# A change to a kernel

A Trainium2 kernel in raw Bass for eight cores. Each change is traced through the code before it is run; then its result is given, and at the end why.

## The inputs

From the reference program:

~~~python
D_MODEL = 1024
BATCH = 2
SEQ = 8192
DEPTH = 1
CHUNK = 64
N_LEFT_CHUNKS = 8
BAND = (N_LEFT_CHUNKS + 1) * CHUNK
MIX_WIDTH = D_MODEL
CONV_WIDTH = MIX_WIDTH // 2
ATTN_WIDTH = MIX_WIDTH - CONV_WIDTH
HEAD_DIM = 64
N_HEADS = ATTN_WIDTH // HEAD_DIM
CONV_KERNEL = 31
MAX_REL = 128
D_FF = 2816
FFN_CONV_KERNEL = 3
IN_COLS = 2 * CONV_WIDTH + 3 * ATTN_WIDTH
EPS = 1e-6
NEG_INF = -1e30
kernel_name = "chunk_causal_conformer_hybrid_block"
def setup_inputs(seed: int = 0) -> dict:
    key = jax.random.key(seed)
    ks = jax.random.split(key, 20)
    L = DEPTH
    nrm = jax.random.normal
    f32 = jnp.float32
    return {
        "x": nrm(ks[0], (BATCH, SEQ, D_MODEL), f32),
        "norm_mix_pre": 1.0 + 0.05 * nrm(ks[1], (L, D_MODEL), f32),
        "w_in": nrm(ks[2], (L, D_MODEL, IN_COLS), f32) * D_MODEL ** -0.5,
        "conv_dw_w": nrm(ks[3], (L, CONV_KERNEL, CONV_WIDTH), f32) * CONV_KERNEL ** -0.5,
        "conv_dw_b": 0.01 * nrm(ks[4], (L, CONV_WIDTH), f32),
        "conv_ln_g": 1.0 + 0.05 * nrm(ks[5], (L, CONV_WIDTH), f32),
        "conv_ln_b": 0.01 * nrm(ks[6], (L, CONV_WIDTH), f32),
        "rel_bias": 0.5 * nrm(ks[7], (L, N_HEADS, 2 * MAX_REL + 1), f32),
        "w_out": nrm(ks[8], (L, MIX_WIDTH, D_MODEL), f32) * MIX_WIDTH ** -0.5,
        "norm_mix_post": 1.0 + 0.05 * nrm(ks[9], (L, D_MODEL), f32),
        "norm_ffn_pre": 1.0 + 0.05 * nrm(ks[10], (L, D_MODEL), f32),
        "w_up": nrm(ks[11], (L, D_MODEL, 2 * D_FF), f32) * D_MODEL ** -0.5,
        "ffn_dw_w": nrm(ks[12], (L, FFN_CONV_KERNEL, 2 * D_FF), f32) * FFN_CONV_KERNEL ** -0.5,
        "ffn_dw_b": 0.01 * nrm(ks[13], (L, 2 * D_FF), f32),
        "w_down": nrm(ks[14], (L, D_FF, D_MODEL), f32) * D_FF ** -0.5,
        "norm_ffn_post": 1.0 + 0.05 * nrm(ks[15], (L, D_MODEL), f32),
    }
~~~

## The kernel

This version passes the check below. Parts that the changes do not touch are left out, as marked.

~~~python
import itertools
import numpy as np
from contextlib import ExitStack
import concourse.bass as bass
import concourse.mybir as mybir
from concourse.bass_utils import run_bass_kernel_spmd
F32 = mybir.dt.float32
BF16 = mybir.dt.bfloat16
AF = mybir.ActivationFunctionType
ALU = mybir.AluOpType
D = 1024
NT = 21
# ... lines 13 to 18 left out
NO = 257
QL = 32
class Waiter:
# ... lines 22 to 24 left out
    def wait_ge(self, sem, n):
        if n > 0 and self.passed.get(sem.name, 0) < n:
            self.eng.wait_ge(sem, n)
            self.passed[sem.name] = n
def plan_projections():
    jobs, count, flip = [], {"act": 0, "dve": 0}, 0
    for g, kinds in ((0, "kkkkvvvv"), (1, "kkkkqqqqv"), (2, "kkkkqqqqvvvv")):
        seen = {"k": 0, "q": 0, "v": 0}
        for kind in kinds:
            copies = []
            for _ in range(2 if (g, kind) == (0, "k") else 1):
# ... lines 36 to 38 left out
                copies.append((eng, count[eng]))
            jobs.append((g, kind, seen[kind], copies))
            seen[kind] += 1
    return jobs, count, flip
# ... lines 43 to 49 stand in the diff
VALUES = ((0, 1), (2, 3), (4,), (5, 6, 7), (8, 9))
DVE_JOBS = (18, 20, 23, 25, 28, 30)
CENTERED = {0: [0], 1: [1], 4: [2], 6: [3], 9: [4], 11: [5], 14: [6], 16: [7]}
# ... lines 53 to 57 left out
def plan_attention(count):
# ... lines 59 to 64 left out
    for P in range(-1, NP):
        if P + 1 < len(jobs):
            n += 1
            c = job[P] = Copy(4 + n % 2, "dve" if P in DVE_JOBS else "act", jobs[P + 1])
# ... lines 69 to 107 stand in the diff
MIX = {}
for _kind, _what in GLU:
    if _kind in ("gate", "val"):
        BLOCK[_kind, _what] = len(BLOCK) + 1
    elif _kind == "mul":
        MIX[_what] = len(MIX) + 1
N_BLOCK, N_MIX = len(BLOCK), len(MIX)
# ... lines 115 to 118 left out
E_AT = {3: 0, 5: 1, 7: 2, 11: 3, 13: 4, 15: 5, 17: 6, 19: 7}
# ... lines 120 to 123 left out
def build_program():
    nc = bass.Bass("TRN2", target_bir_lowering=False)
    dr = lambda name, shape, dt=F32, kind="ExternalInput": nc.dram_tensor(name, shape, dt, kind=kind).ap()
    xw = dr("xw", [NT * 128, D])
    flag_d = dr("flag", [128, 1])
    w_glu_d = dr("w_glu", [128, 8 * 1024])
    w_qkv_d = dr("w_qkv", [D, 1536])
    w_out_d = dr("w_out", [D, D])
    w_up_d = dr("w_up", [D, 2 * DFF])
    w_down_d = dr("w_down", [DFF, D])
    gvec_d = dr("gvec", [4, D])
    wsh_d = dr("wsh", [128, 1280])
    mexp_d = dr("mexp", [128, 128])
# ... lines 137 to 143 stand in the diff
    scr1 = nc.dram_tensor("scr1", [4, 128, 8, NH], BF16).ap()
    scr2 = nc.dram_tensor("scr2", [4, 8, 128, NO], F32).ap()
    with ExitStack() as es:
        big = es.enter_context(nc.sbuf_tensor("big", [128, NB], F32))
        PS = es.enter_context(nc.psum_tensor("ps", [128, 8, 512], F32))
        sem = lambda name: es.enter_context(nc.semaphore(name))
        sems = lambda name, n: [sem("%s%d" % (name, i)) for i in range(n)]
        def view(off, shape, dt):
            n = int(np.prod(shape))
            nb = n * (4 if dt == F32 else 2)
            assert off % 4 == 0 and nb % 4 == 0 and off + nb <= NB * 4, (off, nb)
            ap = big[:, off // 4:(off + nb) // 4]
            if dt != F32:
                ap = ap.bitcast(dt)
            if len(shape) == 2:
                ap = ap.rearrange("p (a b) -> p a b", a=shape[0])
            elif len(shape) == 3:
                ap = ap.rearrange("p (a b c) -> p a b c", a=shape[0], b=shape[1])
            return ap
        ident_f = view(0, [128], F32)
        ident_b = view(512, [128], BF16)
        smat = view(768, [128], BF16)
        gbA = view(1024, [1024], F32)
        gbB = view(5120, [1024], F32)
        cvt = view(9216, [40], F32)
        fdw = view(9600, [44, 4], F32)
# ... lines 170 to 172 left out
        stat = view(10344, [448], F32)
        cols = [0]
        def newstats(n):
            i = cols[0]
            cols[0] += n
            assert cols[0] <= 448
            return [stat[:, i + k:i + k + 1] for k in range(n)]
# ... lines 180 to 190 stand in the diff
        qh = view(63744, [4, 32], BF16)
        pT_ring = [view(o, [2, 512], BF16) for o in (64000, 66048, 68096, 200832, 203648)]
        attn_tok = view(70144, [4, 512], BF16)
        T = [view(64000 + i * 5120, [20, 16, 8], BF16) for i in range(4)]
# ... lines 195 to 201 left out
        zst = [view(108160 + i * 8320, [8 * NO], F32) for i in range(4)]
        mean, var = [view(142080 + i * 1152, [NO], F32) for i in range(2)]
# ... lines 204 to 210 stand in the diff
        W_qkv = view(151680, [8, 1536], BF16)
        wsh = view(200832, [160, 8], BF16)
        mexp = view(203392, [16, 8], BF16)
        htok = view(203648, [512], BF16)
        pT_h = [view(204672 + i * 640, [10 * QL], BF16) for i in range(2)]
# ... lines 216 to 244 left out
        slot_of = lambda w: 12 if w == 0 else (w - 1) % 12
        psb = lambda b: PS[:, b, :]
# ... lines 247 to 249 left out
        def tile_dst(i):
            w = ORDER[i]
            g = group_of(w)
            j = w - GROUP0[g]
# ... lines 254 to 260 stand in the diff
        d_h1r, d_out, d_outl = sems("d_h1r", 2), sems("d_out", 2), sems("d_outl", 2)
        gain_mm, tr1, glu_mm, qkv_mm = sem("gain_mm"), sem("tr1"), sem("glu_mm"), sem("qkv_mm")
        hsc_mm, hav_mm, htr = sem("hsc_mm"), sem("hav_mm"), sem("htr")
        conv_mm, sums_mm, sc_mm, av_mm, job_mm = sem("conv_mm"), sem("sums_mm"), sem("sc_mm"), sem("av_mm"), sem("job_mm")
        wo_mm, tr2, up_mm, dn_mm = sem("wo_mm"), sem("tr2"), sem("up_mm"), sem("dn_mm")
        warmed, sq1, cp1, sig, cpa, expE = sem("warmed"), sem("sq1"), sem("cp1"), sem("sig"), sem("cpa"), sem("expE")
# ... lines 267 to 273 stand in the diff
        nh1_set, mean1, rstd1, vones, vflag, halved, affine = sem("nh1_set"), sem("mean1"), sem("rstd1"), sem("vones"), sem("vflag"), sem("halved"), sem("affine")
        mean2, rstd2, mean3, rstd3, mean4, rstd4, edge_s = sem("mean2"), sem("rstd2"), sem("mean3"), sem("rstd3"), sem("mean4"), sem("rstd4"), sem("edge_s")
# ... lines 276 to 281 left out
        of_copy = {"act": cpa, "dve": cpd}
# ... lines 283 to 312 left out
        for block in BLOCK:
# ... lines 314 to 321 left out
        def b_copy(n, x):
            g, kind, j, _ = seq_b[n - 1]
            if (g, kind) == (0, "k"):
                return (kT[:, j, 0:384], psb(job_bank[n])[:, 128:512]) if x else (kT[:, j, 12 * 128:13 * 128], psb(job_bank[n])[:, 0:128])
            dst, src = copy_parts((g, kind, j))
            return dst, src(job_bank[n])
        def pe_program():
            pe, at = nc.tensor, Waiter(nc.tensor)
            free = {}
            ring = [0]
            def take_bank():
                b = ring[0] % 6
                ring[0] += 1
                if b in free:
                    at.wait_ge(*free[b])
                return b
            def tile_transposes(i):
# ... lines 339 to 342 left out
                for k in range(8):
                    ins = pe.transpose(out=pt[:, k * 128:(k + 1) * 128], in_=ub[:, k * 128:(k + 1) * 128], identity=ident_b)
                ins.then_inc(tr1, 1)
            at.wait_ge(ones_set, 1)
            at.wait_ge(d_g0, 16)
            for h in range(2):
# ... lines 349 to 355 stand in the diff
                elif kind in ("gate", "val"):
                    g, c, h = what
                    lo, N = tokens(g, h)
                    wc = 2 * c + (kind == "val")
                    at.wait_ge(cp1, tiles_of[g] - 2 * (h == 0))
                    at.wait_ge(wg_cast, wc + 1)
                    b = take_bank()
                    for k in range(8):
                        ins = pe.matmul(psb(b)[:, :N], lhsT=W_glu[:, wc, k, :], rhs=uT[g][:, k, lo:lo + N], start=(k == 0), stop=(k == 7))
                    ins.then_inc(glu_mm, 1)
                    free[b] = (sig, MIX[what]) if kind == "gate" else (glu, MIX[what])
            at.wait_ge(d_wqkv, 128)
            made = {}
            for n, (g, kind, j, cs) in enumerate(seq_b, 1):
                at.wait_ge(cp1, tiles_of[g])
                b = take_bank()
                for k in range(8):
                    if kind == "v":
                        ins = pe.matmul(psb(b), lhsT=uT[g][:, k, j * 128:(j + 1) * 128], rhs=W_qkv[:, k, 1024:1536], start=(k == 0), stop=(k == 7))
                    else:
                        lo, N = (96, QL) if (g, kind) == (1, "q") else (0, 128 if g == 1 else 512)
                        col = j * 128 + (512 if kind == "k" else 0)
                        ins = pe.matmul(psb(b)[:, :N], lhsT=W_qkv[:, k, col:col + 128], rhs=uT[g][:, k, lo:lo + N], start=(k == 0), stop=(k == 7))
                ins.then_inc(qkv_mm, 1)
                eng, m = cs[-1]
                free[b] = made[(g, kind, j)] = (of_copy[eng], m)
                if n in HALO_SCORE:
# ... lines 383 to 403 stand in the diff
                            ins = pe.matmul(psb(b)[0:QL, hh * 65:hh * 65 + 65], lhsT=px[:, (hh * 5 + x) * QL:(hh * 5 + x + 1) * QL],
                                            rhs=V1[:, slot_of(4 - x), 2 * hp + hh, :], start=(hh == 0 and x == 0), stop=(hh == 1 and x == 4), skip_group_check=True)
                    ins.then_inc(hav_mm, 1)
                    free[b] = (hnorm, hp + 1)
            at.wait_ge(hnorm, 4)
            b = take_bank()
            assert b == HALO_OUT_BANK
            for c in range(4):
                ins = pe.transpose(out=psb16(b)[:, c * QL:(c + 1) * QL], in_=htok[0:QL, c * 128:(c + 1) * 128], identity=ident_b[0:QL, 0:QL])
            ins.then_inc(htr, 1)
            free[b] = (hcopy, 1)
            def channel_sums(u):
# ... lines 416 to 418 left out
                for j in range(2):
                    blk = 2 * u + j
                    for bank, src in ((6, cb_ring[u % 3]), (7, csq_ring[u % 3])):
                        ins = pe.matmul(psb(bank)[:, :NO], lhsT=smat, rhs=src[:, j, :], start=(blk == 0), stop=(blk == 31))
                ins.then_inc(sums_mm, 1)
            at.wait_ge(d_taps, 48)
            for u in range(16):
# ... lines 426 to 429 left out
                for j in range(2):
# ... lines 431 to 433 left out
                    for m in range(5):
                        ins = pe.matmul(PS[:, b, (m // 4):NO], lhsT=T[u // 2 % 4][:, (2 * u + j) % 4 * 5 + m, :, :].rearrange("p c r -> p (c r)"),
# ... lines 436 to 449 left out
            def job_block(c):
                g, kind, j = c.job
                take_gen(c)
                for k in range(8):
# ... lines 454 to 458 left out
                    ins = pe.matmul(psb(c.bank), lhsT=lhs, rhs=rhs, start=(k == 0), stop=(k == 7))
                ins.then_inc(job_mm, 1)
# ... lines 461 to 466 left out
            def score(s):
                g, hp, pk = STEPS[s]
                if s < 2:
                    at.wait_ge(csq, 32)
                kv_ready(g, "k", hp)
# ... lines 472 to 489 stand in the diff
                    at.wait_ge(vones, 2)
                if s == 0:
                    at.wait_ge(var_s, 2)
                if pk == 0:
                    at.wait_ge(onorm, s // 5)
                at.wait_ge(pmul, s + 1)
# ... lines 496 to 502 stand in the diff
                            x += 1
                ins.then_inc(av_mm, 1)
# ... lines 505 to 517 left out
            at.wait_ge(hcopy, 1)
            def out_tile(i):
                at.wait_ge(gmul2, i - 2)
                if i == 1:
                    at.wait_ge(cpd, count["dve"])
# ... lines 523 to 527 left out
                for half in range(2):
                    for k in range(8):
# ... lines 530 to 533 left out
                        ins = pe.matmul(psb(pair(i) + half)[0:m, :], lhsT=src, rhs=W_out[:, k, half * 512:(half + 1) * 512], start=(k == 0), stop=(k == 7))
                ins.then_inc(wo_mm, 1)
            def ffn_transposes(i):
# ... lines 537 to 542 left out
                for k in range(8):
                    ins = pe.transpose(out=pt[:, k * 128:k * 128 + m], in_=ub[:, k * 128:(k + 1) * 128], identity=ident_b[0:m, 0:m])
# ... lines 545 to 549 left out
            def up_block(si):
# ... lines 551 to 563 left out
                for k, v in [(k, v) for v in range(nv) for k in range(8)] if si < 2 else [(k, v) for k in range(8) for v in range(nv)]:
# ... lines 565 to 567 left out
                    ins = pe.matmul(pu[:, v, 0:mw], lhsT=wr[:, k, :], rhs=u2T[:, k, c0:c0 + mw], start=(k == 0), stop=(k == 7))
                ins.then_inc(up_mm, 1)
            def down_tile(tile):
# ... lines 571 to 576 left out
                for half, f in [(half, f) for f in range(22) for half in range(2)] if i == 0 else [(half, f) for half in range(2) for f in range(22)]:
# ... lines 578 to 581 left out
                    ins = pe.matmul(psb(b + half), lhsT=act_T[:, f, i * 128:(i + 1) * 128], rhs=W_down[:, f, half * 512:(half + 1) * 512],
# ... lines 583 to 592 left out
        def act_program():
# ... lines 594 to 601 left out
            def sigmoid(what):
                g, c, h = what
                N, n = tokens(g, h)[1], MIX[what]
                at.wait_ge(glu_mm, BLOCK["gate", what])
                at.wait_ge(glu, n - 2)
                act.activation(out=sigr[n % 2][:, :N], in_=psb(block_bank["gate", what])[:, :N], func=AF.Sigmoid).then_inc(sig, 1)
            act.dma_start(out=g_row, in_=gvec_d[0:1, :]).then_inc(d_g0, 16)
            act.dma_start(out=ident_f, in_=ident_d).then_inc(d_id, 16)
# ... lines 610 to 616 stand in the diff
                elif kind == "sig":
                    sigmoid(what)
                elif kind == "consts":
# ... lines 620 to 625 stand in the diff
                for x, (eng, m) in enumerate(cs):
                    if eng != "act":
# ... lines 628 to 630 left out
                        at.wait_ge(of_copy[cs[0][0]], cs[0][1])
                    dst, src = b_copy(n, x)
# ... lines 633 to 644 stand in the diff
                        at.wait_ge(hsc_mm, 2 * hp + hh + 1)
# ... lines 646 to 652 stand in the diff
                    at.wait_ge(sums_mm, u - 2)
                    act.activation(out=csq_ring[u % 3][:, j, :], in_=PS[:, 2 * (u % 3) + j, 0:NO], func=AF.Square,
                                   bias=cvt[:, 2 * u + j:2 * u + j + 1]).then_inc(csq, 1)
            at.wait_ge(sums_mm, 16)
            act.mul(out=mean, in_=psb(6)[:, :NO], mul=1.0 / 512).then_inc(lnst, 1)
# ... lines 658 to 660 left out
            act.activation(out=var, in_=var, func=AF.Exp, scale=-0.5).then_inc(lnst, 1)
# ... lines 662 to 667 left out
            def exp_step(s):
                at.wait_ge(sc_mm, s + 1)
                at.wait_ge(av_mm, s - 4)
                act.activation(out=pT_ring[s % 5], in_=PS[:, 2 * (s % 2):2 * (s % 2) + 2, :], func=AF.Exp, scale=0.125).then_inc(pexp, 1)
# ... lines 672 to 735 left out
            for si, (H, j, iv) in enumerate(SEQ):
# ... lines 737 to 754 left out
                act.activation(out=ta[:, m0:1026].rearrange("p (v m) -> p v m", v=nv), in_=pu, func=AF.Identity, scale=fdw[:, cbk, 2:3],
                               bias=fdw[:, cbk, 3:4]).then_inc(ta_s, 1)
# ... lines 757 to 770 left out
        def dve_program():
# ... lines 772 to 790 left out
            for kind, what in GLU:
                if kind == "norm":
                    normalise1(what)
                elif kind == "cast":
# ... lines 795 to 798 left out
            def build_T(k):
# ... lines 800 to 804 left out
                dve.tensor_tensor(out=T[k % 4], in0=wsh[:, k * 20:(k + 1) * 20, :].unsqueeze(2).to_broadcast([128, 20, 16, 8]),
                                  in1=mexp.unsqueeze(1).to_broadcast([128, 20, 16, 8]), op=ALU.mult).then_inc(T_set, 1)
            at.wait_ge(u1, NT)
            at.wait_ge(glu, N_MIX)
            for n, (g, kind, j, cs) in enumerate(seq_b, 1):
                for x, (eng, m) in enumerate(cs):
# ... lines 811 to 814 left out
                        at.wait_ge(of_copy[cs[0][0]], cs[0][1])
                    dst, src = b_copy(n, x)
# ... lines 817 to 832 stand in the diff
                    at.wait_ge(hav_mm, hp + 1)
                    at.wait_ge(hnorm, hp)
                    dve.reciprocal(out=rdh[0:QL, :].unsqueeze(2), in_=ov[:, :, 64:65]).then_inc(hrec, 1)
                    at.wait_ge(hrec, hp + 1)
                    dve.tensor_tensor(out=htok[0:QL, 2 * hp * 64:(2 * hp + 2) * 64].rearrange("p (h d) -> p h d", h=2), in0=ov[:, :, 0:64],
# ... lines 838 to 844 stand in the diff
                b, c2 = 2 * (u % 3), cf[u // 4][:, 2 * u % 8:2 * u % 8 + 2, :]
                at.wait_ge(conv_mm, u + 1)
                dve.tensor_tensor(out=c2, in0=PS[:, b:b + 2, 0:NO], in1=cvt[:, 2 * u:2 * u + 2].unsqueeze(2).to_broadcast([128, 2, NO]), op=ALU.add).then_inc(cadd, 1)
# ... lines 848 to 853 left out
            dve.tensor_tensor(out=var, in0=mean, in1=mean, op=ALU.mult).then_inc(var_s, 1)
            at.wait_ge(var_s, 1)
            dve.scalar_tensor_tensor(out=var, in0=psb(7)[:, :NO], scalar=1.0 / 512, in1=var, op0=ALU.mult, op1=ALU.subtract).then_inc(var_s, 1)
# ... lines 857 to 861 left out
            def scale(q):
# ... lines 863 to 865 left out
                dve.tensor_tensor(out=z, in0=z, in1=var.unsqueeze(1).to_broadcast([128, 4, NO]), op=ALU.mult).then_inc(scaled, 1)
            def swish(i):
# ... lines 868 to 872 left out
                dve.scalar_tensor_tensor(out=cv, in0=th[:, 1:NO, :], scalar=1.0, in1=y[:, 1:NO, :], op0=ALU.add, op1=ALU.mult).then_inc(reord, 1)
                if q:
                    dve.scalar_tensor_tensor(out=conv_h[:, cc, :].unsqueeze(1), in0=th[:, 0:1, 2:4], scalar=1.0, in1=y[:, 0:1, 2:4], op0=ALU.add,
                                             op1=ALU.mult).then_inc(reord, 1)
            def copy_out(c):
# ... lines 878 to 881 left out
                dve.tensor_copy(out=dst, in_=src(c.bank)).then_inc(cpd, 1)
            def out_norm(s):
                g, hp, pk = STEPS[s]
                ov = PS[:, 6:8, 0:260].rearrange("p h (n d) -> p h n d", n=4)
                rd = rden.rearrange("p (h n) -> p h n", h=2).unsqueeze(3)
                n = 4 * (g - 2) + hp
# ... lines 888 to 890 left out
                at.wait_ge(orec, n + 1)
                at.wait_ge(d_at[hp], 64 * (g - 2))
# ... lines 893 to 899 stand in the diff
                if P in SWISH:
                    swish(SWISH[P])
                for q in CENTERED.get(P, ()):
                    center(q)
                for q in SCALED.get(P, ()):
                    scale(q)
# ... lines 906 to 914 stand in the diff
            def gain_mul(i):
                m = rows(i)
# ... lines 917 to 922 left out
                dve.tensor_tensor(out=two(h1r4[i % 4][0:m, :]), in0=PS[0:m, pair(i):pair(i) + 2, :], in1=two(gbB[0:m, :]), op=ALU.mult).then_inc(gmul2, 1)
            def add_x(i):
# ... lines 925 to 929 left out
                dve.scalar_tensor_tensor(out=h1, in0=h1, scalar=rs2[i][0:m, :], in1=xt4[i % 5][0:m, :], op0=ALU.mult, op1=ALU.add).then_inc(h1_s, 1)
            def normalise2(i):
# ... lines 932 to 934 left out
                dve.scalar_tensor_tensor(out=ub4[i % 3][0:m, :], in0=h1r4[i % 4][0:m, :], scalar=rs3[i][0:m, :], in1=gbA[0:m, :],
                                         op0=ALU.mult, op1=ALU.mult).then_inc(u2_s, 1)
# ... lines 937 to 982 left out
            oo, hr, hs = ot[1], h1f[1], [slice(0, 512), slice(512, 1024)]
            at.wait_ge(d_out[1], 16 * 7)
            at.wait_ge(oadd, 14)
            for h in range(2):
                at.wait_ge(sq4, 16 + h)
                dve.tensor_tensor(out=oo[:, hs[h]], in0=psb(down_bank(15) + h), in1=gbB[:, hs[h]], op=ALU.mult).then_inc(omul, 1)
            at.wait_ge(mean4, 16)
            dve.tensor_scalar(out=ms4[16], in0=ss4[16], scalar1=1.0 / D, scalar2=ms4[15], op0=ALU.mult, op1=ALU.add).then_inc(omul, 1)
# ... lines 991 to 993 left out
            for h in range(2):
                dve.scalar_tensor_tensor(out=oo[:, hs[h]], in0=oo[:, hs[h]], scalar=rs4[15], in1=hr[:, hs[h]], op0=ALU.mult, op1=ALU.add).then_inc(oadd, 1)
        def pool_program():
            pool, at = nc.gpsimd, Waiter(nc.gpsimd)
            def rstd(ss, ms, rs, squares, means, done, i, m=128):
                at.wait_ge(squares, i + 1)
                pool.tensor_scalar(out=ms[i][0:m, :], in0=ss[i][0:m, :], scalar1=1.0 / D, scalar2=EPS, op0=ALU.mult, op1=ALU.add).then_inc(means, 1)
                at.wait_ge(nh1_set, 1)
                at.wait_ge(means, i + 1)
# ... lines 1003 to 1009 stand in the diff
                elif kind == "taps":
# ... lines 1011 to 1029 stand in the diff
            at.wait_ge(halved, 1)
            for cc in range(4):
                at.wait_ge(d_zld[cc], 16)
                pool.tensor_scalar(out=zst[cc], in0=zst[cc], scalar1=half_ln[:, cc:cc + 1], scalar2=half_ln[:, 4 + cc:5 + cc], op0=ALU.mult, op1=ALU.add).then_inc(affine, 1)
# ... lines 1034 to 1076 left out
            pool.tensor_scalar(out=ms4[15], in0=ss4[15], scalar1=1.0 / D, scalar2=EPS, op0=ALU.mult, op1=ALU.add).then_inc(mean4, 1)
            at.wait_ge(omul, 18)
            pool.tensor_tensor(out=rs4[15], in0=ms4[16], in1=nh1, op=ALU.pow).then_inc(rstd4, 1)
        def sp_program():
            sp, at = nc.sync, Waiter(nc.sync)
            def load_x(i):
                w = ORDER[i]
                at.wait_ge(u1, i - 7)
                sp.dma_start(out=xring[i % 8], in_=xw[w * 128:(w + 1) * 128, :]).then_inc(d_x[i % 8], 16)
            def load_wg(i):
                sp.dma_start(out=wst[i], in_=w_glu_d[:, i * 1024:(i + 1) * 1024]).then_inc(d_wg[i], 16)
# ... lines 1088 to 1093 left out
            load_wg(6)
            load_wg(7)
# ... lines 1096 to 1108 stand in the diff
                g, c = 2 + q // 4, q % 4
                at.wait_ge(onorm, q + 1)
                for n in range(4):
                    sp.dma_start_transpose(out=attn_outT[:, c, 512 * (g - 2) + 128 * n:512 * (g - 2) + 128 * (n + 1)],
                                           in_=attn_tok[:, n, c * 128:(c + 1) * 128]).then_inc(d_at[c], 16)
            for P in range(NP):
# ... lines 1115 to 1118 left out
                if P in Z_STORE:
                    cc = Z_STORE[P]
                    at.wait_ge(scaled, 2 * cc + 2)
                    sp.dma_start(out=scr2[cc].rearrange("b q n -> q b n"), in_=cf[cc]).then_inc(d_zst[cc], 16)
                if P in Z_LOAD:
                    cc = Z_LOAD[P]
                    at.wait_ge(d_zst[cc], 16)
                    sp.dma_start(out=zst[cc].rearrange("p (r n) -> p r n", r=8), in_=scr2[cc].rearrange("b (c r) n -> (b c) r n", r=8)).then_inc(d_zld[cc], 16)
            def load_x2(i):
# ... lines 1128 to 1130 left out
                sp.dma_start(out=xt4[i % 5][0:m, :], in_=src).then_inc(d_xu[i % 5], 16)
# ... lines 1132 to 1145 left out
            for tile in range(16):
                at.wait_ge(oadd, tile - 1)
                at.wait_ge(d_h1w[(tile + 1) % 4], h1w_count(tile + 1))
                sp.dma_start(out=h1f[tile % 2], in_=h1s[tile * 128:(tile + 1) * 128, :]).then_inc(d_h1r[tile % 2], 16)
                if tile < 15:
                    at.wait_ge(oadd, tile + 1)
                    sp.dma_start(out=out_d[tile * 128:(tile + 1) * 128, :], in_=ot[tile % 2]).then_inc(d_out[tile % 2], 16)
            at.wait_ge(oadd, 16)
            sp.dma_start(out=out_d[15 * 128:16 * 128, 0:512], in_=ot[1][:, 0:512]).then_inc(d_outl[0], 16)
# ... lines 1155 to 1164 left out
_CACHE = {}
def _prep_shared(inp):
# ... lines 1167 to 1176 stand in the diff
    ok = (d >= 0) & (d <= 30)
    ch = cc * 128 + b * 16 + c16
    wsh = np.ascontiguousarray(np.where(ok, w[np.clip(30 - d, 0, 30), ch], f32(0.0)), dtype=f32).reshape(128, 1280)
    w_in = np.asarray(inp["w_in"], f32)[0]
    w_glu = np.ascontiguousarray(w_in[:, 0:1024].reshape(8, 128, 2, 4, 128)[:, :, ::-1].transpose(1, 3, 2, 0, 4)).reshape(128, 8192)
    q = np.arange(128)
    mexp = (q[:, None] // 8 == q[None, :] // 8).astype(f32)
    smat = (q[:, None] % 8 == q[None, :] % 8).astype(f32)
    cw = np.repeat(np.asarray(inp["conv_dw_b"], f32)[0].reshape(32, 16).T[:, None], 8, axis=1).reshape(128, 32)
    cvt = np.ascontiguousarray(np.concatenate([cw] + [np.asarray(inp[k], f32)[0].reshape(4, 128).T for k in ("conv_ln_g", "conv_ln_b")], axis=1))
    fd = np.concatenate([np.asarray(inp["ffn_dw_w"], f32)[0], np.asarray(inp["ffn_dw_b"], f32)], axis=0)
    fdw = np.ascontiguousarray(fd.reshape(4, 44, 128).transpose(2, 1, 0)).reshape(128, 176)
    gvec = np.ascontiguousarray(np.concatenate([np.asarray(inp[k], f32) for k in
                                                ("norm_mix_pre", "norm_mix_post", "norm_ffn_pre", "norm_ffn_post")], axis=0))
    return {
        "w_glu": w_glu, "w_qkv": np.ascontiguousarray(w_in[:, 1024:]),
# ... lines 1193 to 1199 stand in the diff
    x = np.asarray(inputs["x"], np.float32)
    shared = _prep_shared(inputs)
    in_maps = []
    for c in range(8):
        b, s = c // 4, (c % 4) * OWN
        xwin = np.zeros((NT * 128, D), np.float32)
# ... lines 1206 to 1210 left out
        m["flag"] = np.full((128, 1), 1.0 if s > 0 else 0.0, np.float32)
        in_maps.append(m)
# ... lines 1213 to 1215 left out
    res = run_bass_kernel_spmd(nc, in_maps, core_ids=list(range(8)))
    kernel.last_results = res
    out = np.empty((2, 8192, D), np.float32)
# ... lines 1219 to 1222 left out
~~~

## The check

Each version is built for the chip and then run in the instruction-level simulator with its race detector on. The run must end, and the outputs must be finite and agree with the reference within bounds. A version can fail by a data race, a semaphore race, a deadlock, NaN or inf, wrong values, a read of memory that it has not written, or a refusal by the build. The simulator fills memory that was never written with NaN and refuses most reads of bytes that still belong to an earlier tile. The race detector takes semaphore waits and drains, with what follows from them, as order. Queue order serves between TensorE's matmuls and transposes, except in the row-tile case below; on another engine it does not order a compute instruction's write after an earlier compute instruction's read, whatever the distance. It also counts as data races, when nothing orders them, two engines on one PSUM bank and 32-partition quadrant, reads included; two matmuls from different row tiles of one tiling mode into one bank and quadrant; and two Pool instructions in which different Q7 cores both read or both write the same 16 partitions, the cores being counted from each operand's start partition. A wait on an engine's compute instruction covers its earlier compute instructions. Most reads of SBUF or PSUM bytes last written under another tensor's name are refused, padding included.

## Change 1, to the kernel above

~~~diff
--- before.py
+++ after.py
@@ -43,7 +43,8 @@
 STEPS = [(g, hp, pk) for g in range(2, 6) for hp in range(4) for pk in range(5)]
 NS = len(STEPS)
 NP = NS // 2
-PACKS = [(4, [(0, 0, 1), (5, 1, 3)]), (3, [(1, 0, 2), (6, 2, 2)]), (2, [(2, 0, 3), (7, 3, 1)]), (1, [(3, 0, 4)]), (0, [(4, 0, 4)])]
+PACKS = [[(0, 0, 1), (5, 1, 3)], [(1, 0, 2), (6, 2, 2)], [(2, 0, 3), (7, 3, 1)], [(3, 0, 4)], [(4, 0, 4)]]
+NEAR = [(slice(0, 3), 0, 3), (slice(1, 4), 0, 3), (slice(2, 4), 0, 2), (slice(0, 4, 3), 2, 2), (slice(0, 2), 1, 2)]
 class Copy:
     def __init__(self, bank, eng, job):
         self.bank, self.eng, self.job, self.n = bank, eng, job, None
@@ -69,39 +70,37 @@
             count[c.eng] += 1
             c.n = count[c.eng]
     return job
-ORDER = [5, 6, 7, 8, 9, 10, 11, 12, 4] + list(range(13, 21)) + [0, 1, 2, 3]
+ORDER = list(range(5, 17)) + [4] + list(range(17, 21)) + [0, 1, 2, 3]
 GROUP0 = {0: 0, 1: 4, 2: 5, 3: 9, 4: 13, 5: 17}
 def plan_glu():
     out = []
-    def block(g, c, h, between=()):
+    def block(g, c, h, inside=(), behind=()):
         out.extend([("gate", (g, c, h)), ("sig", (g, c, h))])
-        out.extend(between)
+        out.extend(inside)
         out.extend([("val", (g, c, h)), ("mul", (g, c, h))])
-    T, Q, C = (lambda i: ("tile", i)), (lambda i: ("norm", i)), (lambda i: ("cast", i))
-    out += [Q(0), Q(1), Q(2), T(0), C(0), Q(3), T(1)]
-    block(2, 0, 0, [T(2), C(1), T(3), C(2)])
-    out.append(C(3))
-    block(2, 0, 1, [C(4), C(5)])
-    block(2, 1, None, [Q(4)])
-    block(2, 2, None, [Q(5), C(6)])
-    out += [T(4), C(7)]
-    block(2, 3, None, [T(5)])
-    out += [Q(6), ("consts", 0)]
-    block(3, 0, 0, [Q(7)])
-    block(3, 1, 0, [Q(8), T(6)])
-    block(3, 2, 0, [Q(9), T(7)])
-    block(3, 3, 0, [Q(10)])
-    block(3, 0, 1, [Q(11), T(8)])
-    block(3, 1, 1, [Q(12), T(9)])
-    block(3, 2, 1, [Q(13), T(10), ("taps", 0)])
-    block(3, 3, 1, [T(11), ("wqkv", 0)])
-    out += [Q(14), T(12)]
+        out.extend(behind)
+    T, Q, U, C, W = [lambda i, k=k: (k, i) for k in ("tile", "square", "norm", "cast", "wqkv")]
+    out += [Q(0), U(0), Q(1), U(1), Q(2), U(2), T(0), C(0), Q(3), U(3), T(1), T(2)]
+    block(2, 0, 0, [C(1), T(3), C(2)], [C(3)])
+    block(2, 0, 1, [C(4), C(5)], [Q(4)])
+    block(2, 1, None, [], [Q(5), U(4), C(6)])
+    block(2, 2, None, [U(5), C(7)], [T(4), Q(6)])
+    block(2, 3, None, [T(5), U(6)], [Q(7)])
+    block(3, 0, 0, [T(6)], [U(7)])
+    block(3, 1, 0, [Q(8), W(0), W(1), T(7)], [U(8)])
+    block(3, 0, 1, [Q(9), W(2), W(3), ("consts", 0)], [U(9)])
+    block(3, 1, 1, [Q(10), W(4), W(5), T(8)], [U(10)])
+    block(3, 2, None, [Q(11), W(6), W(7), T(9)], [U(11)])
+    block(3, 3, None, [("taps", 0), T(10)], [Q(12), U(12), T(11)])
+    block(4, 0, None, [Q(13), T(12)], [U(13)])
+    block(4, 1, None, [Q(14), T(13)], [U(14)])
+    block(4, 2, None, [Q(15), T(14)], [U(15)])
+    block(4, 3, None, [Q(16), T(15)], [U(16), T(16)])
     for c in range(4):
-        block(4, c, None, [Q(15 + c), ("wqkv", 1 + c), T(13 + c)])
+        block(5, c, None, [Q(17 + c)] + [T(16 + c)] * (c > 0), [U(17 + c)])
         block(1, c, None)
-    for c in range(4):
-        block(5, c, None, [Q(19 + c)] * (c < 2) + [("wqkv", 5 + c)] * (c < 3) + [T(17 + c)])
         out.append(("store", c))
+    out.append(T(20))
     return out
 GLU = plan_glu()
 BLOCK = {}
@@ -137,7 +136,8 @@
     smat_d = dr("smat", [128, 128])
     cvt_d = dr("cvt", [128, 40])
     fdw_d = dr("fdw", [128, 44 * 4])
-    biasT_d = dr("biasT", [8, 128, 640])
+    biasT_d = dr("biasT", [128, 8, 256])
+    cfar_d = dr("cfar", [128, 8])
     ident_d = dr("ident", [128, 128])
     out_d = dr("out", [OWN, D], F32, "ExternalOutput")
     h1s = nc.dram_tensor("h1s", [OWN, D], F32).ap()
@@ -180,11 +180,15 @@
         warm = newstats(1)[0]
         half_ln = stat[:, cols[0]:cols[0] + 8]
         cols[0] += 8
+        cfar = stat[:, cols[0]:cols[0] + 8]
+        cols[0] += 8
+        nfar = stat[:, cols[0]:cols[0] + 8]
+        cols[0] += 8
         ss1, ms1, rs1 = newstats(NT), newstats(NT), newstats(NT)
         ss2, ms2, rs2 = newstats(NQ), newstats(NQ), newstats(NQ)
         ss3, ms3, rs3 = newstats(NQ), newstats(NQ), newstats(NQ)
         ss4, ms4, rs4 = newstats(17), newstats(17), newstats(16)
-        E = view(12288, [8, 1024], BF16)
+        E = view(12288, [8, 4, 128], BF16)
         kT = view(28672, [4, 13 * 128], BF16)
         V1 = view(41984, [13, 8, 65], BF16)
         qT = [view(55552 + i * 4096, [4, 512], BF16) for i in range(2)]
@@ -204,7 +208,7 @@
         cb_ring = [view(144384 + i * 1152, [2, NO], BF16) for i in range(3)]
         csq_ring = [view(147840 + i * 1152, [2, NO], BF16) for i in range(3)]
         tanh_b = [view(o, [4, NO], F32) for o in (146304, 142080)]
-        etmp = [view(o, [640], F32) for o in (101120, 103680, 60032)]
+        near = [view(101120, [5, 256], F32), view(60032, [3, 256], F32)]
         uT = {2: view(124800, [8, 512], BF16), 1: view(132992, [8, 128], BF16), 0: view(135040, [8, 512], BF16)}
         for i in range(3):
             uT[3 + i] = view(176256 + i * 8192, [8, 512], BF16)
@@ -254,7 +258,7 @@
             return uT[g][:, :, j * 128:(j + 1) * 128]
         d_g0, d_id, d_const, d_taps, d_gain2, d_gain3 = sem("d_g0"), sem("d_id"), sem("d_const"), sem("d_taps"), sem("d_gain2"), sem("d_gain3")
         d_x, d_wg, d_wqkv = sems("d_x", 8), sems("d_wg", 8), sem("d_wqkv")
-        d_hst, d_hld, d_bias, d_biasp = sems("d_hst", 4), sems("d_hld", 4), sems("d_bias", 3), sems("d_biasp", 3)
+        d_hst, d_hld, d_bias = sems("d_hst", 4), sems("d_hld", 4), sems("d_bias", 2)
         d_zst, d_zld, d_wout = sems("d_zst", 4), sems("d_zld", 4), sem("d_wout")
         d_xu, d_h1w, d_wup, d_wdown = sems("d_xu", 5), sems("d_h1w", 4), sems("d_wup", NRING), sem("d_wdown")
         d_at = sems("d_at", 4)
@@ -267,7 +271,7 @@
         hexp, csq, lnst, pexp, tanh_s = sem("hexp"), sem("csq"), sem("lnst"), sem("pexp"), sem("tanh_s")
         sq2, sq3, cp2, xs_cp, ta_s, gelu_s, sq4 = sem("sq2"), sem("sq3"), sem("cp2"), sem("xs_cp"), sem("ta_s"), sem("gelu_s"), sem("sq4")
         ones_set, gain_cp, idb, u1, wg_cast, glu = sem("ones_set"), sem("gain_cp"), sem("idb"), sem("u1"), sem("wg_cast"), sem("glu")
-        cpd, T_set, E_cp, hmul, hrec, hnorm, hcopy = sem("cpd"), sem("T_set"), sem("E_cp"), sem("hmul"), sem("hrec"), sem("hnorm"), sem("hcopy")
+        cpd, T_set, far_neg, E_mask, hmul, hrec, hnorm, hcopy = sem("cpd"), sem("T_set"), sem("far_neg"), sem("E_mask"), sem("hmul"), sem("hrec"), sem("hnorm"), sem("hcopy")
         cadd, cbf, var_s, centered, scaled, reord = sem("cadd"), sem("cbf"), sem("var_s"), sem("centered"), sem("scaled"), sem("reord")
         pmul, orec, onorm = sem("pmul"), sem("orec"), sem("onorm")
         gmul2, h1_s, u2_s, tap1, tap0, ffmul, omul, oadd = sem("gmul2"), sem("h1_s"), sem("u2_s"), sem("tap1"), sem("tap0"), sem("ffmul"), sem("omul"), sem("oadd")
@@ -349,7 +353,7 @@
                 ins = pe.matmul(psb(4 + h), lhsT=ones, rhs=g_row[:, h * 512:(h + 1) * 512], start=True, stop=True)
             ins.then_inc(gain_mm, 1)
             free[4] = free[5] = (gain_cp, 1)
-            tiles_of = {2: 4, 3: 8, 1: 9, 4: 13, 5: 17, 0: 21}
+            tiles_of = {2: 4, 3: 8, 4: 12, 1: 13, 5: 17, 0: 21}
             for kind, what in GLU:
                 if kind == "tile":
                     tile_transposes(what)
@@ -383,21 +387,24 @@
                     hp = HALO_SCORE[n]
                     for key in ((0, "k", hp), (1, "k", hp), (1, "q", hp)):
                         at.wait_ge(*made[key])
+                    hb = [take_bank(), take_bank()]
+                    for x in range(5):
+                        kk = slot_of(4 - x) * 128
+                        for hh in range(2):
+                            p0 = hh * 64
+                            ins = pe.matmul(psb(hb[hh])[:, x * QL:(x + 1) * QL], lhsT=kT[p0:p0 + 64, hp, kk:kk + 128], rhs=qh[p0:p0 + 64, hp, :],
+                                            start=(x == 0), stop=(x == 4), skip_group_check=True)
+                            if x == 4:
+                                ins.then_inc(hsc_mm, 1)
                     for hh in range(2):
-                        b, p0 = take_bank(), hh * 64
-                        for x in range(5):
-                            kk = slot_of(4 - x) * 128
-                            ins = pe.matmul(psb(b)[:, x * QL:(x + 1) * QL], lhsT=kT[p0:p0 + 64, hp, kk:kk + 128], rhs=qh[p0:p0 + 64, hp, :],
-                                            start=(x == 0), stop=(x == 4), skip_group_check=True)
-                        ins.then_inc(hsc_mm, 1)
-                        free[b] = (hexp, 2 * hp + hh + 1)
+                        free[hb[hh]] = (hexp, 2 * hp + hh + 1)
                 if n in HALO_AV:
                     hp = HALO_AV[n]
                     for x in range(4):
                         at.wait_ge(*made[(0, "v", x)])
                     at.wait_ge(*made[(1, "v", 0)])
                     at.wait_ge(vflag, 2)
-                    at.wait_ge(hmul, hp + 1)
+                    at.wait_ge(hmul, 2 * hp + 2)
                     b, px = take_bank(), pT_h[hp % 2]
                     for hh in range(2):
                         for x in range(5):
@@ -472,18 +479,19 @@
                 kv_ready(g, "q", hp)
                 at.wait_ge(pexp, s - 1)
                 pp = PS[:, 2 * (s % 2):2 * (s % 2) + 2, :]
-                e0, segs = PACKS[pk]
-                for hh in range(2):
-                    p0, o = hh * 64, 0
-                    for x, (j, i0, ni) in enumerate(segs):
-                        kk = slot_of(GROUP0[g] - 4 + j) * 128
+                segs = PACKS[pk]
+                o = 0
+                for x, (j, i0, ni) in enumerate(segs):
+                    kk = slot_of(GROUP0[g] - 4 + j) * 128
+                    for hh in range(2):
+                        p0 = hh * 64
                         ins = pe.matmul(pp[:, hh, o:o + ni * 128], lhsT=kT[p0:p0 + 64, hp, kk:kk + 128], rhs=qT[g % 2][p0:p0 + 64, hp, i0 * 128:(i0 + ni) * 128],
                                         start=(x == 0), stop=(x == len(segs) - 1), skip_group_check=True)
-                        o += ni * 128
+                    o += ni * 128
                 ins.then_inc(sc_mm, 1)
             def values(s):
                 g, hp, pk = STEPS[s]
-                for j, i0, ni in PACKS[pk][1]:
+                for j, i0, ni in PACKS[pk]:
                     if j >= 4:
                         kv_ready(g, "v", j - 4)
                 if g >= 4:
@@ -496,7 +504,7 @@
                 pT = pT_ring[s % 5]
                 for hh in range(2):
                     x = 0
-                    for (j, i0, ni) in PACKS[pk][1]:
+                    for (j, i0, ni) in PACKS[pk]:
                         for i in range(i0, i0 + ni):
                             ins = pe.matmul(psb(6 + hh)[:, i * 65:i * 65 + 65], lhsT=pT[:, hh, x * 128:(x + 1) * 128],
                                             rhs=V1[:, slot_of(GROUP0[g] - 4 + j), 2 * hp + hh, :], start=(pk == 0 and x == 0), stop=(pk == 4 and x == 3), skip_group_check=True)
@@ -610,7 +618,7 @@
             at.wait_ge(nh1_set, 1)
             act.activation(out=warm, in_=nh1, func=AF.Square).then_inc(warmed, 1)
             for kind, what in GLU:
-                if kind == "norm":
+                if kind == "square":
                     square1(what)
                 elif kind == "tile":
                     tile_copy(what)
@@ -620,6 +628,7 @@
                     act.dma_start(out=flag, in_=flag_d).then_inc(d_const, 16)
                     act.dma_start(out=cvt, in_=cvt_d).then_inc(d_const, 16)
                     act.dma_start(out=fdw, in_=fdw_d.rearrange("p (a b) -> p a b", a=44)).then_inc(d_const, 16)
+                    act.dma_start(out=cfar, in_=cfar_d).then_inc(d_const, 16)
             at.wait_ge(u1, NT)
             at.wait_ge(glu, N_MIX)
             for n, (g, kind, j, cs) in enumerate(seq_b, 1):
@@ -633,12 +642,11 @@
                     act.copy(out=dst, in_=src).then_inc(cpa, 1)
                 if n in E_AT:
                     h = E_AT[n]
-                    if h < 3:
-                        at.wait_ge(d_bias[h], 16)
-                    else:
-                        at.wait_ge(d_biasp[h % 3], 16 * (h // 3))
+                    at.wait_ge(d_bias[h // 5], 16)
+                    at.wait_ge(far_neg, 1)
                     at.wait_ge(glu_mm, N_BLOCK)
-                    act.activation(out=E[:, h, 0:640], in_=etmp[h % 3], func=AF.Exp).then_inc(expE, 1)
+                    act.activation(out=E[:, h, 1:3, :], in_=near[h // 5][:, h % 5, :].rearrange("p (j x) -> p j x", j=2), func=AF.Exp,
+                                   bias=nfar[:, h:h + 1]).then_inc(expE, 1)
                 if n in HALO_SCORE:
                     hp = HALO_SCORE[n]
                     for hh in range(2):
@@ -646,7 +654,7 @@
                         at.wait_ge(hav_mm, hp - 1)
                         act.activation(out=pT_h[hp % 2][:, hh * 5 * QL:(hh + 1) * 5 * QL], in_=psb(halo_bank[hp][hh])[:, 0:5 * QL], func=AF.Exp,
                                        scale=0.125).then_inc(hexp, 1)
-            at.wait_ge(d_const, 48)
+            at.wait_ge(d_const, 64)
             for u in range(16):
                 for j in range(2):
                     at.wait_ge(cadd, u + 1)
@@ -817,16 +825,15 @@
                     dve.tensor_copy(out=dst, in_=src).then_inc(cpd, 1)
                 if n % 2 == 0 and n <= 8:
                     build_T(n // 2 - 1)
-                if n - 1 in E_AT:
-                    h = E_AT[n - 1]
-                    at.wait_ge(expE, h + 1)
-                    dve.tensor_copy(out=E[:, h, 640:1024], in_=E[:, h, 0:384]).then_inc(E_cp, 1)
                 if n in HALO_SCORE:
                     hp = HALO_SCORE[n]
                     px4 = pT_h[hp % 2].rearrange("p (h j x) -> p h j x", h=2, x=QL)
-                    ev = E[:, 2 * hp:2 * hp + 2, 0:640].rearrange("p h (j x) -> p h j x", x=128)[:, :, :, 128 - QL:128]
+                    ev = E[:, 2 * hp:2 * hp + 2, :, 128 - QL:128]
                     at.wait_ge(hexp, 2 * hp + 2)
-                    dve.tensor_tensor(out=px4, in0=px4, in1=ev, op=ALU.mult).then_inc(hmul, 1)
+                    at.wait_ge(E_mask, 2)
+                    dve.tensor_tensor(out=px4[:, :, 4, :], in0=px4[:, :, 4, :], in1=ev[:, :, 0, :], op=ALU.mult).then_inc(hmul, 1)
+                    at.wait_ge(expE, 2 * hp + 2)
+                    dve.tensor_tensor(out=px4[:, :, 0:2, :], in0=px4[:, :, 0:2, :], in1=ev[:, :, 1:3, :], op=ALU.mult).then_inc(hmul, 1)
                 if n in HALO_AV:
                     hp = HALO_AV[n]
                     ov = psb(hav_bank[hp])[0:QL, 0:130].rearrange("p (h d) -> p h d", h=2)
@@ -838,7 +845,7 @@
                                       in1=rdh[0:QL, :].unsqueeze(2).to_broadcast([QL, 2, 64]), op=ALU.mult).then_inc(hnorm, 1)
             at.wait_ge(htr, 1)
             dve.tensor_copy(out=attn_h, in_=psb16(HALO_OUT_BANK)[:, 0:4 * QL].rearrange("p (c t) -> p c t", c=4)).then_inc(hcopy, 1)
-            at.wait_ge(d_const, 48)
+            at.wait_ge(d_const, 64)
             for c in range(4):
                 at.wait_ge(d_hst[c], 16)
             for u in range(16):
@@ -893,7 +900,7 @@
                 dve.tensor_tensor(out=attn_tok[:, :, 2 * hp * 64:(2 * hp + 2) * 64].rearrange("p n (h d) -> p h n d", h=2), in0=ov[:, :, :, 0:64],
                                   in1=rd.to_broadcast([128, 2, 4, 64]), op=ALU.mult).then_inc(onorm, 1)
             at.wait_ge(cadd, 16)
-            at.wait_ge(E_cp, 8)
+            at.wait_ge(expE, 8)
             for P in range(-1, NP):
                 if P >= 1 and P % 5 in (0, 3):
                     out_norm(2 * P - 1 if P % 5 == 0 else 2 * P - 2)
@@ -906,9 +913,11 @@
                 for s in (2 * P + 2, 2 * P + 3):
                     if s < NS:
                         g, hp, pk = STEPS[s]
-                        e0 = PACKS[pk][0]
                         at.wait_ge(pexp, s + 1)
-                        dve.tensor_tensor(out=pT_ring[s % 5], in0=pT_ring[s % 5], in1=E[:, 2 * hp:2 * hp + 2, e0 * 128:(e0 + 4) * 128], op=ALU.mult).then_inc(pmul, 1)
+                        pb = pT_ring[s % 5].rearrange("p h (i x) -> p h i x", i=4)
+                        blocks_of, e0, ne = NEAR[pk]
+                        pb = pb[:, :, blocks_of, :]
+                        dve.tensor_tensor(out=pb, in0=pb, in1=E[:, 2 * hp:2 * hp + 2, e0:e0 + ne, :], op=ALU.mult).then_inc(pmul, 1)
                 if P in jobs and jobs[P].eng == "dve":
                     copy_out(jobs[P])
             out_norm(NS - 1)
@@ -1003,7 +1012,7 @@
                 pool.tensor_tensor(out=rs[i][0:m, :], in0=ms[i][0:m, :], in1=nh1[0:m, :], op=ALU.pow).then_inc(done, 1)
             pool.memset(nh1, -0.5).then_inc(nh1_set, 1)
             for kind, what in GLU:
-                if kind == "norm":
+                if kind == "square":
                     rstd(ss1, ms1, rs1, sq1, mean1, rstd1, what)
                 elif kind == "wqkv":
                     pool.dma_start(out=W_qkv[:, what, :], in_=w_qkv_v[:, what, :]).then_inc(d_wqkv, 16)
@@ -1011,19 +1020,22 @@
                     pool.dma_start(out=wsh, in_=wsh_d.rearrange("p (a b) -> p a b", b=8)).then_inc(d_taps, 16)
                     pool.dma_start(out=mexp, in_=mexp_d.rearrange("p (a b) -> p a b", b=8)).then_inc(d_taps, 16)
                     pool.dma_start(out=smat, in_=smat_d).then_inc(d_taps, 16)
+            at.wait_ge(d_const, 64)
+            pool.tensor_scalar(out=nfar, in0=cfar, scalar1=-1.0, scalar2=None, op0=ALU.mult).then_inc(far_neg, 1)
             at.wait_ge(u1, NT)
             at.wait_ge(tr1, NT)
             at.wait_ge(glu, N_MIX)
             pool.memset(V1[:, :, :, 64:65], 1.0).then_inc(vones, 1)
-            at.wait_ge(d_const, 48)
+            at.wait_ge(d_const, 64)
             at.wait_ge(vones, 1)
             for a, b in ((0, 4), (12, 13)):
                 pool.tensor_scalar(out=V1[:, a:b, :, 64:65], in0=V1[:, a:b, :, 64:65], scalar1=flag, scalar2=1e-30,
                                    op0=ALU.mult, op1=ALU.max).then_inc(vflag, 1)
+            at.wait_ge(glu_mm, N_BLOCK)
+            pool.memset(E[:, :, 0:4:3, :], 1.0).then_inc(E_mask, 1)
+            at.wait_ge(E_mask, 1)
+            pool.memset(E[0:64, :, 0:4:3, 64:128], 0.0).then_inc(E_mask, 1)
             pool.tensor_scalar(out=half_ln, in0=cvt[:, 32:40], scalar1=0.5, scalar2=None, op0=ALU.mult).then_inc(halved, 1)
-            for h in range(3, 8):
-                at.wait_ge(expE, h - 2)
-                pool.dma_start(out=etmp[h % 3], in_=biasT_d[h]).then_inc(d_biasp[h % 3], 16)
             at.wait_ge(av_mm, 20)
             at.wait_ge(vflag, 2)
             pool.memset(V1[:, 0:4, :, 64:65], 1.0).then_inc(vones, 1)
@@ -1096,13 +1108,13 @@
             for i in range(6, NT):
                 load_x(i)
             for c in range(4):
-                at.wait_ge(glu, MIX[5, c, None])
+                at.wait_ge(glu, MIX[1, c, None])
                 sp.dma_start(out=scr1[c], in_=hglu[:, c, :, :]).then_inc(d_hst[c], 16)
                 if c == 0:
                     at.wait_ge(wg_cast, 8)
                     at.wait_ge(gain_mm, 1)
-                    for h in range(3):
-                        sp.dma_start(out=etmp[h], in_=biasT_d[h]).then_inc(d_bias[h], 16)
+                    sp.dma_start(out=near[0], in_=biasT_d[:, 0:5, :]).then_inc(d_bias[0], 16)
+                    sp.dma_start(out=near[1], in_=biasT_d[:, 5:8, :]).then_inc(d_bias[1], 16)
                 at.wait_ge(d_hst[c], 16)
                 sp.dma_start(out=hin[:, c, :, :], in_=scr1[c].rearrange("(b c) s n -> (c s) b n", c=16)).then_inc(d_hld[c], 16)
             def transpose_out(q):
@@ -1167,10 +1179,11 @@
     f32 = np.float32
     rel = np.asarray(inp["rel_bias"], f32)[0]
     ki = np.arange(128)[:, None]
-    qi = np.arange(640)[None, :]
+    qi = np.arange(256)[None, :]
     idx = np.clip(qi - ki, -128, 128) + 128
     dc = qi // 64 - ki // 64
-    biasT = np.ascontiguousarray(np.where((dc >= 0) & (dc <= 8), rel[:, idx], f32(-30000.0)), dtype=f32)
+    biasT = np.ascontiguousarray(np.where(dc >= 0, rel[:, idx], f32(-30000.0)).transpose(1, 0, 2), dtype=f32)
+    cfar = np.ascontiguousarray(np.broadcast_to(rel[:, 256], (128, 8)), dtype=f32)
     w = np.asarray(inp["conv_dw_w"], f32)[0]
     c16, s, cc, b, m, r = np.ogrid[0:16, 0:8, 0:4, 0:8, 0:5, 0:8]
     d = 8 * m + r - s
@@ -1193,7 +1206,7 @@
         "w_out": np.ascontiguousarray(np.asarray(inp["w_out"], f32)[0]),
         "w_up": np.ascontiguousarray(np.asarray(inp["w_up"], f32)[0]),
         "w_down": np.ascontiguousarray(np.asarray(inp["w_down"], f32)[0]),
-        "gvec": gvec, "wsh": wsh, "mexp": mexp, "smat": smat, "cvt": cvt, "fdw": fdw, "biasT": biasT,
+        "gvec": gvec, "wsh": wsh, "mexp": mexp, "smat": smat, "cvt": cvt, "fdw": fdw, "biasT": biasT, "cfar": cfar,
         "ident": np.eye(128, dtype=f32),
     }
 def kernel(**inputs):
~~~

### Trace

1. The hunks in order.
- `PACKS` loses its offset; `NEAR` gives pack blocks and E blocks.
- `ORDER` moves window 4 to position 12; `plan_glu` splits "norm" into "square" and "norm", and runs group 3 in 6 blocks instead of 8.
- DRAM: `biasT` becomes [128, 8, 256]; `cfar` is new.
- `stat` gains 16 columns; `E` shrinks to [8, 4, 128].
- `near` replaces `etmp`; `d_bias` has two members, `d_biasp` and `E_cp` go, `far_neg` and `E_mask` come.
- `tiles_of`, the halo and main score loop orders, and the `hmul` counts change.
- ACT exponentiates blocks 1 and 2 with bias `nfar`; `d_const` waits become 64.
- DVE multiplies only listed blocks; Pool makes `nfar` and the masks; SP waits `MIX[1, c, None]` and loads `near`.
- The host builds the two new arrays.

2. Do `NEAR` blocks meet the right E block? The block distance is i+4-j.
- pk 0: (0,0,1) gives 4, (5,1,3) gives 0,1,2. `slice(0, 3), 0, 3` pairs 4,0,1 with E 0,1,2; distance 2 stays.
- pk 1 holds 3,4,0,1; `slice(1, 4)` takes 4,0,1.
- pk 2 holds 2,3,4,0; `slice(2, 4), 0, 2` takes 4,0.
- pk 3 holds 1,2,3,4; `slice(0, 4, 3), 2, 2` takes 1 and 4 with E 2 and 3.
- pk 4 holds 0..3; `slice(0, 2), 1, 2` takes 0 and 1.
All match.

3. Is a skipped factor of 1 right? At distance 2 the least offset is 256-127=129, clipped to 128, entry 256, which is `cfar`. ACT computes exp(bias-cfar), so every key's weight is divided by the same per-head constant and the normalisation removes it. At distance 4, dc = 8+qi//64-ki//64 exceeds 8 only for keys 0..63 and queries 64..127, exactly `E[0:64, :, 0:4:3, 64:128]` set to 0. Distance 0 masking is -30000, whose exponential is 0. The transpose gives [128, 8, 256] as declared.

4. Halo: x is the distance, because the key is `slot_of(4 - x)` and the query window is 4. `px4[:, :, 4, :]` uses E 0, `px4[:, :, 0:2, :]` uses E 1 and 2, columns 96..127. Two increments per hp give `hmul` 2hp+2, which PE now awaits: 2 at hp 0, 4 at hp 1, 8 at hp 3. The two products write disjoint slices, so no wait between them is needed.

5. Who writes E first? Pool waits `glu_mm` N_BLOCK, memsets blocks 0 and 3, waits `E_mask` 1, then zeroes the corner. Both start at partition 0, so the core split agrees, and the wait orders the overlap. ACT waits N_BLOCK too and writes blocks 1:3, disjoint bytes. DVE waits `E_mask` 2 and `expE` 2hp+2; before the attention loop it waits `expE` 8. E ends at 20480, inside its old range, below kT. Closed by those waits.

6. `nfar`: ACT issues four const DMAs, 64 in all. Pool waits 64, computes, increments `far_neg`; ACT waits it before the first activation. Could Pool stall before that? Its GLU loop waits only on squares, which ACT issues in the same list order. No cycle. Every printed `d_const` wait asks for the full 64, so no partial sum can release one. The elided lines may hold other such waits; none is judged.

7. Does the new GLU list ever need a later item?
- First trips: T0..T2 precede gate (2,0,0), which needs 2 copies; C(1) comes before its val, which needs `wg_cast` 2; T(3) precedes (2,0,1), which needs 4.
- Middle: (2,3) uses wc 6,7 after C(6),C(7). (3,0,0) needs 6: T4,T5 done. (3,0,1) needs 8: T7 sits in (3,1,0). (4,0) needs 12: T11 is behind (3,3).
- End: (5,0) needs 17: T16 is behind (4,3). Group 1 needs 13. T17..T19 follow U17..U19; T20 follows U20.
Each T has its U earlier, and U runs at most two ahead of T after the start. U(3) precedes T(1), but PE does not wait for U(3) to run T(1). `ORDER` puts groups 2,3,4,1,5,0 at 4,8,12,13,17,21 tiles, matching `tiles_of`. The list is acyclic on its printed waits.

8. The block count falls from 50 to 46, which rotates the six-bank ring. `take_bank` derives its waits from `free`; the lines that fill `halo_bank` and `job_bank` are left out. Taking both halo banks first keeps their order. Nothing printed fixes a bank by number here.

9. Interleaving heads alternates row tiles 0..63 and 64..127. Do two share a bank? Halo uses `psb(hb[hh])`, main scores use `pp[:, hh, ...]`: one bank per row tile, so no conflict. Within a bank only x=0 has start, and later columns find bits clear and overwrite. The Trainium skill (TensorE page) states that matmuls complete in program order, so `hsc_mm` 2hp+1 is head 0's and the single `sc_mm` covers both.

10. Earlier weight loads: W(0) now follows Pool's rstd 8. ACT's square 8 follows sig (3,1,0), after PE has used wc 7 and so after all eight casts. What else lies under `W_qkv` is left out.

11. `near[0]` spans 101120..106240, exactly the first two old buffers. `near[1]` spans 60032..63104, 512 bytes beyond the old end, below `qh` at 63744 but inside qT[1] (59648..63744). Are reads finished before group 3's q is copied there? DVE waits `expE` 8; PE's wait for `hnorm` 4 follows DVE's `expE` 8, so ACT's later job copies come after as well. Before the load, SP waits `wg_cast` 8, `gain_mm` 1 and `MIX[1, 0, None]`. That point has u1 at least 18, where the old one had 20; whether 62592..63104, or any `near` byte, is under a live x or u buffer depends on left-out views.

12. `hglu`: block (1,c) now follows (5,c), and SP stores after `MIX[1, c, None]`, the last product for c. DVE increments `glu` in list order, so all chunks are covered.

13. Are the operands legal? bf16 SBUF products with three free dimensions, Pool memsets in SBUF, and an activation with a [128,1] fp32 bias; all start at partition 0. The cfar DMA is a plain copy.

14. No printed line gives a fault. The riskiest new access is `near[1]`, closed on the later side by `expE` 8 and on the earlier side by SP's waits as far as printed; the remaining doubt is the left-out views beneath it and `W_qkv`. The forecast is a pass.

Verdict before the run: it passes the check (chance of passing: 77 in 100).

### Result

The version passed the check. It also gave the right result on a Trainium2 chip.

## Why change 1 passed

A near version deadlocked:

~~~text
DeadlockException: Deadlock detected!
simulate(): machine quiescent with 5 timeline(s) still parked — deadlock:
  Core 0: ACT is stuck at I-6072 (EventSemaphore, just before kernel.py:649): far_neg (Sem212) is 0 and must be >= 1. Nothing found on this core adds to it.
  Core 0: PL is stuck at I-8887 (EventSemaphore, just before kernel.py:1031): d_const (Sem102) is 48 and must be >= 64. Everything found on this core that adds to it has run; ACT I-5927 (DMACopy, kernel.py:632) is the last in program order.
[cut]
~~~

From that version to this one (the hunks that bear on the fault; 5 others are left out):

~~~diff
--- before.py
+++ after.py
@@ -631,4 +629,5 @@
                     act.dma_start(out=cvt, in_=cvt_d).then_inc(d_const, 16)
                     act.dma_start(out=fdw, in_=fdw_d.rearrange("p (a b) -> p a b", a=44)).then_inc(d_const, 16)
+                    act.dma_start(out=cfar, in_=cfar_d).then_inc(d_const, 16)
             at.wait_ge(u1, NT)
             at.wait_ge(glu, N_MIX)
@@ -1022,4 +1021,6 @@
                     pool.dma_start(out=mexp, in_=mexp_d.rearrange("p (a b) -> p a b", b=8)).then_inc(d_taps, 16)
                     pool.dma_start(out=smat, in_=smat_d).then_inc(d_taps, 16)
+            at.wait_ge(d_const, 64)
+            pool.tensor_scalar(out=nfar, in0=cfar, scalar1=-1.0, scalar2=None, op0=ALU.mult).then_inc(far_neg, 1)
             at.wait_ge(u1, NT)
             at.wait_ge(tr1, NT)
~~~

The place where it could most easily have broken is the new chain behind the far bias: ACT's `act.dma_start(out=cfar, in_=cfar_d).then_inc(d_const, 16)` raises the constants' count from 48 to 64, and Pool's `pool.tensor_scalar(out=nfar, in0=cfar, ...).then_inc(far_neg, 1)`, behind `at.wait_ge(d_const, 64)`, gives the count ACT awaits before the E exponentials.

The near version already has ACT's `far_neg` wait and a later Pool wait for `d_const` 64, but lacks both lines and the Pool wait in front of `nfar`. Its three DMAs `flag`, `cvt` and `fdw` give 3 * 16 = 48, so Pool is parked at `d_const` 48 of 64, with I-5927 the last that adds. `far_neg` has no writer, so ACT is parked at I-6072. The message says both: nothing found adds to `far_neg`, and everything that adds to `d_const` has run. Each gap alone would park an engine: without the `nfar` line ACT would still wait, and without the DMA Pool would still wait (not run).

The deciding rule comes from the code and the message: a wait needs as many increments as it asks for. No cycle follows here. The four DMAs stand inside ACT's GLU list, before its first `far_neg` wait, and Pool's own waits in that list need only counts issued earlier.

The trace in hindsight. Step 6 decided it: four DMAs, 64, then `far_neg`.

False words:
- Step 6, "waits only on squares": `rstd` also waits `nh1_set` and `means`, both Pool's own earlier increments; the finding stands.
- Step 8, "Nothing printed fixes a bank by number here": `free[4] = free[5] = (gain_cp, 1)` does, in the same ring.
- Step 13, "products with three free dimensions": `px4[:, :, 4, :]` has two.
- Step 1, "`stat` gains 16 columns": its view stays `[448]`; `cfar` and `nfar` take 16 more of those columns.
- Step 6, "before the first activation": ACT's `warm` and sigmoid activations come earlier; the `far_neg` wait stands before the first E exponential.

Steps 7, 8, 10 and 11 rested partly on left-out lines. The pass settles the views under `near` and `W_qkv` and the left-out bank tables for the simulator, and the chip result was right.

Recounted and correct: 50 and 46 blocks, `tiles_of`, the `NEAR` pairs, 20480, 106240, 63104, 18 and 20.

To carry over. When a change adds a wait or raises a wait's count on a shared DMA semaphore, add up the increments of every issued DMA and find the instruction that raises each new semaphore, placed before its waiter on a path that does not need that waiter.
